# A change to a kernel

A Trainium2 kernel in Tile. Each change is traced through the code before it is run; then its result is given, and at the end why.

## The inputs

From the reference program:

~~~python
D_MODEL = 1024
BATCH = 1
SEQ = 512
DEPTH = 2
HEAD_DIM = 64
EPS = 1e-6
NEG_INF = -1e30
A_HEADS = 8
A_BRANCHES = ((128, 1), (512, 4), (2048, 16))
T5_BUCKETS = 32
T5_MAX_DIST = 1024
B_HEADS = 8
B_Q_RANK = 768
B_KV_RANK = 256
B_NOPE = 64
B_ROPE = 32
B_V = 64
ROPE_BASE = 10000.0
ATTN_BLOCK = 128
C_GROUPS = 8
C_GROUP_W = 64
C_CHUNK = 128
C_WIDTH = C_GROUPS * C_GROUP_W
D_HEADS = 8
GRID_W = 64
NA_ROWS = 8
NA_COLS = 16
FFN_HIDDEN = -(-8 * D_MODEL // (3 * 256)) * 256
A_WIDTH = A_HEADS * HEAD_DIM
D_WIDTH = D_HEADS * HEAD_DIM
EVEN_IN = 3 * A_WIDTH + B_Q_RANK + B_KV_RANK + B_ROPE
EVEN_MIX = A_WIDTH + B_HEADS * B_V
ODD_IN = 2 * C_WIDTH + 3 * D_WIDTH
ODD_MIX = C_WIDTH + D_WIDTH
N_EVEN = (DEPTH + 1) // 2
N_ODD = DEPTH // 2
DEPTH_2 = 1
HEAD_SIZE = 64
D_RWKV = D_MODEL
N_HEADS_RWKV = D_RWKV // HEAD_SIZE
DECAY_RANK = 64
AAA_RANK = 64
GATE_RANK = 128
VRES_RANK = 32
D_CONV = D_MODEL
CONV_WIDTH = 31
D_FF = 4 * D_MODEL
RMS_EPS = 1e-6
LN_EPS = 1e-5
DEPTH_3 = 1
def setup_inputs(seed=0):
    out = dict(first_inputs(seed))
    for name, value in second_inputs(seed + 1).items():
        if name != "x":
            out[name + "_2"] = value
    for name, value in third_inputs(seed + 2).items():
        if name != "x":
            out[name + "_3"] = value
    return out
def setup_inputs(seed=0):
    import zlib
    import numpy as np
    out = dict(_drawn_inputs(seed))
    spreads = {}
    factors = {'w_decay_up_2': 5.265,
     'k_k_2': 2.712,
     'gn_gain_2': 4.637,
     'gn_bias_2': 8.0,
     'conv_b_2': 8.0,
     'conv_ln_gain_2': 4.426,
     'conv_ln_bias_2': 8.0,
     'rel_bias_3': 6.65,
     'norm_mix_g_3': 3.576,
     'm_conv_w_3': 3.237,
     'm_conv_b_3': 200.0,
     'm_norm_g_3': 27.861,
     'da_lambda_3': 8.0,
     'da_norm_g_3': 25.915,
     'norm_ffn_g_3': 4.461,
     'ffn_conv_b_3': 4.79,
     'norm_ple_g_3': 200.0,
     'w_ple_gate_3': 28.744,
     'norm_final_g_3': 24.369,
     'p_3': 8.0,
     'w_ple_3': 8.0}
    for name, (base, spread) in spreads.items():
        noise = np.random.default_rng([zlib.crc32(name.encode()), seed]).standard_normal(out[name].shape)
        drawn = base * np.exp(spread * noise) if base else spread * noise
        out[name] = __import__('jax').numpy.asarray(drawn.astype(out[name].dtype))
    for name, factor in factors.items():
        out[name] = (out[name] * factor).astype(out[name].dtype)
    return out
~~~

## The kernel

This version passes the check below. Parts that the changes do not touch are left out, as marked.

~~~python
import math
from contextlib import ExitStack
import numpy as np
import concourse.bass as bass
import concourse.tile as tile
from concourse import mybir
F32 = mybir.dt.float32
F32R = mybir.dt.float32r
I32 = mybir.dt.int32
AF = mybir.ActivationFunctionType
ALU = mybir.AluOpType
AX = mybir.AxisListType
PSUM = bass.MemoryType.PSUM
T = 512
NB = 4
# ... lines 16 to 19 left out
class Prog:
    def __init__(self, tc, ctx, a, dbg=None):
# ... lines 22 to 28 left out
        self.sp = pool("small", bufs=2)
# ... lines 30 to 37 left out
        self.ones_r = self.cp.tile([128, 128], F32R, name="ones")
        nc.vector.tensor_scalar(out=self.ones_r, in0=self.ident, scalar1=0.0, scalar2=1.0, op0=ALU.mult, op1=ALU.add)
        self.ones = fr(self.ones_r)
# ... lines 41 to 50 left out
    def tmp(self, name, parts=128):
        return self.sp.tile([parts, T], F32, tag="tmp", name=name, bufs=3)
    def sq(self, name):
        return self.sp.tile([128, T], F32, tag="sq", name=name, bufs=2)
    def dump(self, name, ap_or_fn):
        if self.dbg is not None and name in self.dbg:
            ap_or_fn(self.dbg[name])
    def params(self, group, items):
# ... lines 59 to 62 left out
        stages = [self.tmp(f"parst_{group}{i}")[:, 0:128] for i in range(nt)]
# ... lines 64 to 83 left out
    def wsplit(self, n, width, loads, perm=None):
# ... lines 85 to 87 left out
        with self.tc.high_priority():
            raw = self.wp.tile([128, n, width], F32, tag="raw", name="raw")
            for dst, src in loads:
                nc.sync.dma_start(out=dst(raw), in_=src)
            for k in range(0, n, m):
                r = raw[:, k:min(n, k + m), :]
                hi = self.wp.tile([128, min(m, n - k), width], F32R, tag="whi", name="whi", bufs=4)
                lo = self.wp.tile([128, min(m, n - k), width], F32R, tag="wlo", name="wlo", bufs=4)
                parts.append((hi, lo))
# ... lines 97 to 102 left out
    def mm3(self, ps, whi, wlo, xhi, xlo, start, stop):
        nc = self.nc
        first = nc.tensor.matmul(ps, lhsT=whi, rhs=xhi, start=start, stop=False)
        nc.tensor.matmul(ps, lhsT=whi, rhs=xlo, start=False, stop=False)
        nc.tensor.matmul(ps, lhsT=wlo, rhs=xhi, start=False, stop=stop)
        return first
    def issue_after(self, ins, earlier):
        self.tc.add_manual_dep(ins.ins, earlier.ins.name,
                               mybir.DependencyInfo(mybir.DependencyClass.NoSync, mybir.DependencyReason.DATA),
                               reason="issue order")
    def queue_after_sum(self, ins, k):
        if self.norm_ins is not None and k == self.norm_k:
            self.issue_after(ins, self.norm_ins)
            self.norm_ins = None
    def slab(self, W, k0, n, ranges, perm=None):
        width = sum(w for _, w in ranges)
        loads, off = [], 0
        for c0, w in ranges:
            loads.append((lambda t, off=off, w=w: t[:, :, off:off + w],
# ... lines 122 to 124 left out
    def gemm_fm(self, W, kbase, act, groups, evac, perm=None):
        nk = len(act)
        for ranges, tiles in groups:
            pss = [self.pg.tile([128, T], F32, tag="g", name="psg") for _ in tiles]
            step = 2 * (T // sum(w for _, w in ranges)) if len(tiles) < 3 else 2
            for k0 in range(0, nk, step):
                n = min(step, nk - k0)
                w_of = self.slab(W, kbase + k0, n, ranges, perm)
                for mi, (_, off, w) in enumerate(tiles):
# ... lines 134 to 139 left out
            self.last_mm = i
            for mi, (tid, off, w) in enumerate(tiles):
# ... lines 142 to 162 left out
    def split(self, t, c, pool=None, tag="h", gain=None):
        nc = self.nc
        hi, lo = self.hbuf(c, pool, tag)
        if gain is None:
            nc.scalar.copy(hi, t)
            nc.vector.tensor_tensor(out=lo, in0=t, in1=fr(hi), op=ALU.subtract)
        else:
            nc.scalar.activation(out=hi, in_=t, func=AF.Copy, scale=gain)
            self.split_ins = nc.vector.scalar_tensor_tensor(out=lo, in0=t, scalar=gain, in1=fr(hi), op0=ALU.mult, op1=ALU.subtract)
        return hi, lo
    def sqadd(self, ss, t, c, scale=1.0):
        nc = self.nc
        if c == 0:
            nc.scalar.activation(out=ss, in_=t, func=AF.Square, scale=scale)
        else:
            sq = self.sq("sq")
            nc.scalar.activation(out=sq, in_=t, func=AF.Square, scale=scale)
            (nc.gpsimd if c < 4 else nc.vector).tensor_tensor(out=ss, in0=ss, in1=sq, op=ALU.add)
    def sumsq(self, tiles, scale=None, before=None):
        ss = self.sp.tile([128, T], F32, tag="ss", name="ss")
        last = self.sp.tile([128, T], F32, tag="RSTD", name="sql", bufs=2)
        n = len(tiles)
        for c in range(n):
            if before is not None:
                before(c)
        for c, t in enumerate(tiles):
            sc = scale(c) if scale else 1.0
            if c < n - 1:
                self.sqadd(ss, t, c, scale=sc)
            else:
                self.nc.scalar.activation(out=last, in_=t, func=AF.Square, scale=sc)
        return [ss, last]
    def colsum(self, sss, after=None):
        nc = self.nc
        sss = sss if isinstance(sss, list) else [sss]
        ps = self.ps("s", "ps_sum")
        for i, ss in enumerate(sss):
            for b in range(NB):
                first = i == 0 and b == 0
                self.sum_ins = nc.tensor.matmul(ps[:, 0:8] if first else ps[:, b * 2:b * 2 + 2],
                                                lhsT=ss[:, b * 128:(b + 1) * 128],
                                                rhs=self.one_z if first else self.ones[:, 0:2],
                                                start=first, stop=i == len(sss) - 1 and b == NB - 1)
                if after is not None:
# ... lines 207 to 223 left out
    def bcast(self, y, pool=None, tag="RSTD"):
        nc = self.nc
        yh = self.sp.tile([128, NB], F32R, tag="bc_h", name="bc_h")
        yl = self.sp.tile([128, NB], F32R, tag="bc_l", name="bc_l")
        nc.vector.tensor_copy(yh, y)
        nc.vector.tensor_tensor(out=yl, in0=y, in1=fr(yh), op=ALU.subtract)
        ps = self.ps("t", "ps_bc")
        for i, v in enumerate((yh, yl)):
            d = self.sp.tile([128, NB, 128], F32R, tag="sq", name="diag")
# ... lines 233 to 238 left out
    def rstd(self, ss, n, eps, bc=True, after=None):
        nc = self.nc
        s = self.colsum(ss, after)
        v = self.sp.tile([128, NB], F32, tag="rs_v", name="rs_v")
        nc.vector.tensor_scalar(out=v, in0=s, scalar1=1.0 / n, scalar2=eps, op0=ALU.mult, op1=ALU.add)
        y = self.rsqrt_col(v)
        return y, (self.bcast(y) if bc else None)
    def norm_in(self, gain):
        act = {}
        def before(c):
            act[c] = self.split(self.x[c], c, gain=self.col(gain[0], gain[1] + c))
        ss = self.sumsq(self.x, before=before)
        act = [act[c] for c in range(8)]
        y, R = self.rstd(ss, 1024, 1e-6)
        self.norm_ins = self.sum_ins
        return act, y, R
    def resid(self, tid, ps):
        self.nc.vector.tensor_tensor(out=self.x[tid], in0=self.x[tid], in1=ps, op=ALU.add)
    def load_x(self, src):
        nc = self.nc
        with self.tc.tile_pool(name="xload", bufs=1) as p:
# ... lines 260 to 271 left out
def fm_groups(c0, n, per=4, last=()):
    out, m = [], 0
    sizes = [per] * ((n - sum(last)) // per) + list(last)
    for k in sizes:
        out.append(([(c0 + m * 128, k * 128)], [(m + i, i * 128, 128) for i in range(k)]))
        m += k
    return out
class Block1:
# ... lines 280 to 283 left out
    def attend(self, scores, bias, vt, odd, po):
        nc = self.nc
        PT = self.app.tile([128, NB, T], F32, tag="PT", name="PT", bufs=2)
        for qb in range(NB):
# ... lines 288 to 292 left out
            if bias is not None:
                nc.vector.tensor_tensor_reduce(out=p, in0=ps, in1=bias(qb), scale=1.0, scalar=3.0e38,
                                               op0=ALU.add, op1=ALU.min, accum_out=mn)
                nc.scalar.activation(out=p, in_=p, func=AF.Exp, scale=-1.0, bias=mn, accum_out=den)
            else:
                nc.vector.tensor_reduce(out=mn, in_=ps, axis=AX.X, op=ALU.min)
                nc.scalar.activation(out=p, in_=ps, func=AF.Exp, scale=-1.0, bias=mn, accum_out=den)
# ... lines 300 to 302 left out
            else:
                nc.scalar.activation(out=p, in_=p, func=AF.Copy, scale=den)
# ... lines 305 to 315 left out
    def evac_v(self, v, y):
        nc = self.nc
        def f(b, ps, c0=0):
            nc.scalar.activation(out=v[:, b, c0:c0 + ps.shape[-1]], in_=ps, func=AF.Copy, scale=y[:, b:b + 1])
        return f
    def toeplitz_table(self, tab, onehot, add, nh, name):
# ... lines 322 to 326 left out
        for c in range(0, n, T):
            w = min(T, n - c)
            oh, ad, o = self.tmp("oh")[0:32, 0:w], self.tmp("ad")[0:nh, 0:w], self.tmp("o")[0:nh, 0:w]
# ... lines 330 to 348 left out
    def layer0(self):
        nc, a, tc = self.nc, self.a, self.tc
        with ExitStack() as st:
# ... lines 352 to 376 left out
            ssq = self.sp.tile([128, T], F32, tag="ss", name="ssq")
            sskv = self.sp.tile([128, T], F32, tag="ss", name="sskv")
            cq, kpe = {}, {}
            def ev_c(m, ps):
                if m == 8:
                    t = self.tmp("kpe")
# ... lines 383 to 385 left out
                t = self.tmp("cq")
# ... lines 387 to 394 left out
            gr.append(([(2560, 32)], [(8, 0, 32)]))
# ... lines 396 to 414 left out
            def ev_uq(tid, ps):
# ... lines 416 to 422 left out
                sh = self.tmp("rsh")
                nc.scalar.copy(sh, ps)
                t = self.tmp("rt")
                nc.vector.tensor_tensor(out=t, in0=ps, in1=CR, op=ALU.mult)
                sw = self.tmp("rsw")
# ... lines 428 to 474 left out
            self.gemm_fm(a["ev_w_out"][0], 4, [mix[4 + i] for i in range(4)], fm_groups(0, 8, last=LAST), self.resid)
    def rope(self, t, C, S):
        nc = self.nc
        sw = self.tmp("kswap")[64:96, :]
# ... lines 479 to 484 left out
    def ffn_swiglu(self, layer, extra=None):
# ... lines 486 to 488 left out
        with self.tc.tile_pool(name="ffn", bufs=1) as fp:
            if extra is not None:
                extra = extra(fp)
            for c0, n in ((0, 12), (12, 10)):
                hid = {}
                part = {}
                def ev(tid, ps):
# ... lines 496 to 498 left out
                    if kind == "g":
                        nc.scalar.activation(out=t, in_=t, func=AF.Silu)
                        part[c] = t
                        if extra is not None and c % 4 == 0:
# ... lines 503 to 507 left out
                for c in range(0, n, 2):
                    f = (c0 + c) * 128
                    groups.append(([(f, 256), (2816 + f, 256)],
                                   [(("g", c), 0, 128), (("g", c + 1), 128, 128), (("u", c), 256, 128), (("u", c + 1), 384, 128)]))
                self.gemm_fm(Wgu, 0, act, groups, ev)
                self.gemm_fm(Wd, c0, [hid[c] for c in range(n)], fm_groups(0, 8, last=LAST if c0 else ()), self.resid)
    def layer1(self):
        nc, a, tc = self.nc, self.a, self.tc
        with tc.tile_pool(name="rpb", bufs=1) as p:
# ... lines 517 to 525 left out
        with ExitStack() as st:
# ... lines 527 to 546 left out
            def ev_vs(b, ps):
                nc.scalar.activation(out=v[:, b, :], in_=ps, func=AF.Gelu_apprx_tanh, scale=y[:, b:b + 1])
# ... lines 549 to 577 left out
            Rn = self.tmp("Rn")
# ... lines 579 to 585 left out
            def ev_u(m, ps):
                t = self.tmp("nu")
# ... lines 588 to 593 left out
            for m in range(4):
# ... lines 595 to 600 left out
                t = self.tmp("sg")
# ... lines 602 to 610 left out
            for h in range(8):
# ... lines 612 to 623 left out
                for cb, s0 in enumerate((0, 8, 24, 32)):
# ... lines 625 to 630 left out
                    nc.vector.tensor_tensor_reduce(out=p, in0=ps[:, 0:256], in1=B[:, (cb + 1) // 2 if cb < 3 else 2].rearrange("p a m -> p (a m)"),
                                                   scale=1.0, scalar=3.0e38, op0=ALU.add, op1=ALU.min, accum_out=mn)
                    nc.scalar.activation(out=p, in_=p, func=AF.Exp, scale=-1.0, bias=mn, accum_out=den)
# ... lines 634 to 636 left out
                    else:
                        nc.scalar.activation(out=p, in_=p, func=AF.Copy, scale=den)
# ... lines 639 to 656 left out
            self.gemm_fm(a["od_w_out"][0], 4, [mix[4 + i] for i in range(4)], fm_groups(0, 8, last=LAST), self.resid)
class Block2:
# ... lines 659 to 682 left out
    def modulated(self, R, A, sh):
        nc = self.nc
        act = []
        for c in range(8):
            t = self.tmp("h")
            hi, lo = self.hbuf(c)
            nc.vector.scalar_tensor_tensor(out=t, in0=self.x[c], scalar=A[:, c:c + 1], in1=R, op0=ALU.mult, op1=ALU.mult)
            nc.scalar.activation(out=hi, in_=t, func=AF.Identity, bias=sh[:, c:c + 1])
            self.split_ins = nc.vector.scalar_tensor_tensor(out=lo, in0=t, scalar=sh[:, c:c + 1], in1=fr(hi),
                                                            op0=ALU.add, op1=ALU.subtract)
            act.append((hi, lo))
        return act
    def double_norm(self, gain, eps1, eps2):
        nc = self.nc
        gq = self.sp.tile([128, 8, 2], F32, tag="gq", name="gq", bufs=1)
        nc.vector.tensor_copy(gq[:, :, 0], self.ones[:, 0:8])
        g = self.col(gain, 0, 8)
        nc.vector.tensor_tensor(out=gq[:, :, 1], in0=g, in1=g, op=ALU.mult)
        gq0 = self.sp.tile([128, 8], F32, tag="gq0", name="gq0", bufs=1)
        nc.vector.memset(gq0, 0.0)
        nc.vector.tensor_copy(gq0[:, 0:2], gq[:, 0, :])
        ps = self.ps("s", "ps_sum2")
        with self.tc.high_priority():
            for c in range(8):
                sq = self.tmp("sqn")
                nc.scalar.activation(out=sq, in_=self.x[c], func=AF.Square)
                for b in range(NB):
                    first = c == 0 and b == 0
                    nc.tensor.matmul(ps[:, 0:8] if first else ps[:, b * 2:b * 2 + 2],
                                     lhsT=sq[:, b * 128:(b + 1) * 128], rhs=gq0 if first else gq[:, c, :],
                                     start=first, stop=c == 7 and b == NB - 1)
        sums = ps[:, 0:8].rearrange("p (b c) -> p b c", c=2)
        v = self.sp.tile([128, NB, 2], F32, tag="rs_v2", name="rs_v2", bufs=1)
        nc.vector.tensor_scalar(out=v, in0=sums, scalar1=1.0 / 1024, scalar2=eps1, op0=ALU.mult, op1=ALU.add)
        v2 = self.sp.tile([128, NB], F32, tag="rs_v", name="rs_v2")
        nc.vector.tensor_scalar(out=v2, in0=v[:, :, 1], scalar1=-eps1, scalar2=None, op0=ALU.add)
        nc.vector.scalar_tensor_tensor(out=v2, in0=v[:, :, 0], scalar=eps2, in1=v2, op0=ALU.mult, op1=ALU.add)
        def y1(after):
            w = self.sp.tile([128, NB], F32, tag="rs_v", name="rs_v1")
            self.issue_after(nc.vector.tensor_copy(w, v[:, :, 0]), after)
            return self.rsqrt_col(w)
        return self.rsqrt_col(v2), y1
    def block2(self, R12, y1):
# ... lines 726 to 728 left out
        y_d = tc.dram_tile([8, 128, T], F32, name="dram_y")
        glo_d = tc.dram_tile([128, T], F32, name="dram_glo")
        g_d = tc.dram_tile([16, 128, T], F32, name="dram_gates")
# ... lines 732 to 736 left out
        with ExitStack() as st:
            self.psum_phase(st, {"p": 2, "st": 1, "y": 1}, {"s": "p", "t": "p", "i": "y"})
            R1 = self.bcast(y1(self.split_ins))
            for c in range(8):
                nc.vector.scalar_tensor_tensor(out=self.x[c], in0=self.x[c], scalar=self.col("final_gain", c), in1=R1,
                                               op0=ALU.mult, op1=ALU.mult)
                nc.sync.dma_start(out=x_d[c], in_=self.x[c])
            self.dump("x1", lambda d: [nc.sync.dma_start(out=d[i], in_=self.x[i]) for i in range(8)])
            rst = ExitStack()
            rp = rst.enter_context(tc.tile_pool(name="rwkv", bufs=1))
            self.rp = rp
            low = {}
            self.mu1 = rp.tile([128, 26], F32, name="mu1")
            nc.vector.tensor_scalar(out=self.mu1, in0=self.col("mu_shift_2", 0, 26), scalar1=-1.0, scalar2=1.0,
                                    op0=ALU.mult, op1=ALU.add)
            self.nka = rp.tile([128, 8], F32, name="nka")
            nc.vector.tensor_scalar(out=self.nka, in0=self.col("k_a_2", 0, 8), scalar1=-1.0, scalar2=None, op0=ALU.mult)
            def ev_low(m, ps):
                xs = self.shift(ps, 24 + m, self.tmp("xs_low"))
                if m == 0:
                    tw = rp.tile([128, T], F32, tag="tw", name="tw")
                    alo = rp.tile([128, T], F32, tag="alo", name="alo")
                    nc.scalar.activation(out=tw[0:64, :], in_=xs[0:64, :], func=AF.Tanh)
                    nc.gpsimd.memset(tw[64:128, :], 0.0)
                    nc.gpsimd.memset(tw[64:65, :], 1.0)
                    nc.gpsimd.memset(alo[0:64, :], 0.0)
                    nc.scalar.copy(alo[64:128, :], xs[64:128, :])
                    low["w"], low["a"] = tw, alo
# ... lines 765 to 781 left out
            self.zK = [rp.tile([128, 8, 128], F32, tag=f"zK{i}", name=f"zK{i}") for i in range(2)]
            for t in self.zV + self.zD + self.zK:
# ... lines 784 to 786 left out
            def wide_out(ks, last=()):
                gm = self.mod[:, 16:24]
                def res(tid, ps):
                    x = self.x[tid]
                    if last:
# ... lines 792 to 794 left out
                self.gemm_fm(a["w_out_2"][0], ks[0], [actm[k] for k in ks], fm_groups(0, 8, last=last), res)
            def y_buf(c):
                if c < 2:
                    if c == 0:
                        low["y"] = rp.tile([128, 4, T], F32R, tag="MLR", name="ya01", bufs=2)
                    return low["y"][:, 2 * c, :], low["y"][:, 2 * c + 1, :]
                if c < 5:
                    t = rp.tile([128, 2, T], F32R, tag=("ar", "KB", "VU")[c - 2], name="ya", bufs=2)
                    return t[:, 0, :], t[:, 1, :]
                tag, n = ("rot", 6) if c < 7 else ("ct", 2)
                return [rp.tile([128, T], F32R, tag=tag, name="ya", bufs=n) for _ in range(2)]
            def y_glo():
                gl = rp.tile([128, T], F32, tag="glu", name="glow", bufs=3)
                nc.sync.dma_start(out=gl, in_=glo_d)
# ... lines 809 to 827 stand in the diff
                    hi, lo = y_buf(c)
                    nc.scalar.copy(hi, gt)
                    nc.vector.tensor_tensor(out=lo, in0=gt, in1=fr(hi), op=ALU.subtract)
                    actm[c] = (hi, lo)
            def reload_x():
                for c in range(8):
                    if c < 4:
                        if c % 2 == 0:
                            xt = rp.tile([128, 2, T], F32, tag=f"zK{c // 2}", name="xt")
                        self.x[c] = xt[:, c % 2, :]
                    else:
                        self.x[c] = rp.tile([128, T], F32, tag=("tw", "alo", "E", "kE")[c - 4], name="xt")
# ... lines 840 to 843 left out
            def filler(f):
                with tc.high_priority(offset=self.fill_offset):
                    if f[0] == "c":
                        self.conv_tiles(W, act, int(f[1]), int(f[2]), z)
                    elif f[0] == "g":
                        self.gate_tiles(W, act, int(f[1]), int(f[2]), g_d)
                    elif f[0] == "m":
                        for c in range(int(f[1]), int(f[1]) + int(f[2])):
                            gt = self.tmp("gz")
                            nc.sync.dma_start(out=gt, in_=g_d[8 + c])
                            nc.gpsimd.tensor_tensor(out=z[c], in0=z[c], in1=gt, op=ALU.mult)
                    elif f[0] == "h":
                        self.gate_tiles(W, act, 8 + int(f[1]), int(f[2]), g_d)
                    elif f[0] == "z":
                        self.gate_tiles(W, act, 8 + int(f[1]), int(f[2]), None, z)
                    elif f[0] == "l":
                        self.last_mm = None
                    else:
# ... lines 862 to 868 stand in the diff
            self.rwkv_invert(P)
            for f in order[0].split():
                filler(f)
            for p in range(8):
                low["y7"] = self.rwkv_steps(P, y_d)
                if p < 7:
                    P = self.rwkv_prep(W, act, p + 1, low)
                    self.rwkv_invert(P)
                for f in order[p + 1].split():
# ... lines 878 to 880 left out
    def shift(self, ps, mcol, out):
        nc = self.nc
        pp = self.rp.tile([128, T + 1], F32, tag="pp", name="pp", bufs=1)
        nc.gpsimd.memset(pp[:, 0:1], 0.0)
        nc.scalar.activation(out=pp[:, 1:T + 1], in_=ps, func=AF.Copy, scale=self.col("mu_shift_2", mcol))
        nc.vector.scalar_tensor_tensor(out=out, in0=ps, scalar=self.mu1[:, mcol:mcol + 1], in1=pp[:, 0:T],
# ... lines 887 to 889 left out
        return self.rp.tile([128, T], F32, tag="rot", name=name, bufs=6)
# ... lines 891 to 893 left out
    def rwkv_prep(self, W, act, p, low):
        nc, a, tc, rp = self.nc, self.a, self.tc, self.rp
# ... lines 896 to 906 left out
        ps = self.psp("ps_w")
        for b in range(NB):
            nc.tensor.matmul(ps[:, b * 128:(b + 1) * 128], lhsT=low["w"][:, b * 128:(b + 1) * 128], rhs=WD,
# ... lines 910 to 912 left out
        ps = self.psp("ps_a")
        nc.tensor.matmul(ps, lhsT=WA, rhs=low["a"], start=True, stop=True)
        at = self.rot("a")
        nc.scalar.activation(out=at, in_=ps, func=AF.Sigmoid, bias=self.col("a0_2", p))
        ps = self.psp("ps_cum")
# ... lines 918 to 920 left out
        E = rp.tile([128, 8, 65], F32, tag="E", name="E")
        nc.gpsimd.memset(E[:, :, 0:1], 1.0)
        nc.scalar.activation(out=E[:, :, 1:65], in_=c8(ps), func=AF.Exp)
        Ei = self.rot("Ei")
        nc.scalar.activation(out=Ei, in_=ps, func=AF.Exp, scale=-1.0)
        GC = rp.tile([128, 8], F32, tag="GC", name="GC", bufs=2)
        nc.vector.tensor_copy(GC, E[:, :, 64])
# ... lines 928 to 933 left out
        nc.scalar.activation(out=kk, in_=k, func=AF.Copy, scale=self.col("k_k_2", p))
        sq = self.rp.tile([128, T], F32, tag="ct", name="kksq", bufs=2)
        nc.scalar.activation(out=sq, in_=k, func=AF.Square, scale=self.col("k_k_2", p))
        ps = self.psp("ps_kn")
        for b in range(NB):
            nc.tensor.matmul(ps[:, b * 2:b * 2 + 2], lhsT=sq[:, b * 128:(b + 1) * 128], rhs=self.bones[:, 0:128:64],
# ... lines 940 to 945 left out
        nc.scalar.activation(out=t, in_=at, func=AF.Identity, scale=self.col("k_a_2", p), bias=self.nka[:, p:p + 1])
        nc.vector.scalar_tensor_tensor(out=k, in0=t, scalar=1.0, in1=k, op0=ALU.add, op1=ALU.mult)
        nc.scalar.copy(c8(sq), y8.unsqueeze(2).to_broadcast([128, 8, 64]))
        ps = self.psp("ps_kt")
        for b in range(NB):
            nc.tensor.transpose(ps[:, b * 128:(b + 1) * 128], sq[:, b * 128:(b + 1) * 128], self.ident)
        nc.vector.tensor_tensor(out=kk, in0=kk, in1=ps, op=ALU.mult)
        ar = rp.tile([128, 8, 2, 64], F32, tag="ar", name="ar", bufs=2)
        nc.vector.scalar_tensor_tensor(out=ar[:, :, 0, :], in0=c8(kk), scalar=-1.0, in1=E[:, :, 0:64],
                                       op0=ALU.mult, op1=ALU.mult)
        nc.vector.tensor_tensor(out=ar[:, :, 1, :], in0=c8(r), in1=E[:, :, 1:65], op=ALU.mult)
        nc.gpsimd.tensor_tensor(out=kk, in0=kk, in1=at, op=ALU.mult)
        kE = rp.tile([128, 8, 128], F32, tag="kE", name="kE")
        nc.vector.tensor_tensor(out=kE[:, :, 0:64], in0=c8(k), in1=c8(Ei), op=ALU.mult)
        nc.vector.tensor_tensor(out=kE[:, :, 64:128], in0=c8(kk), in1=c8(Ei), op=ALU.mult)
        MLR = rp.tile([128, 2, 8, 2, 64], F32, tag="MLR", name="MLR", bufs=2)
        ML, MR = MLR[:, :, :, 0, :], MLR[:, :, :, 1, :]
        for e in range(2):
            es = slice(64 * e, 64 * e + 64)
            kz = self.zK[e]
            nc.scalar.copy(kz[es], kE[es])
# ... lines 967 to 977 left out
        nc.gpsimd.tensor_tensor(out=kE, in0=kE, in1=GC.unsqueeze(2).to_broadcast([128, 8, 128]), op=ALU.mult)
        KB = rp.tile([128, 8, 128], F32, tag="KB", name="KB", bufs=2)
        for c0 in (0, 4):
            ps = self.psp("ps_kb")
            for c in range(4):
                nc.tensor.transpose(ps[:, c * 128:(c + 1) * 128], kE[:, c0 + c, :], self.ident)
# ... lines 984 to 986 left out
        for c0 in (0, 4):
# ... lines 988 to 992 left out
        ps = self.psp("ps_bon")
        nc.tensor.matmul(ps, lhsT=self.bones, rhs=t, start=True, stop=True)
        bon = self.sp.tile([128, T], F32, tag="RSTD", name="bon", bufs=2) if p % 3 == 2 else self.rp.tile([128, T], F32, tag="bon", name="bon", bufs=2)
# ... lines 996 to 999 left out
    def rwkv_invert(self, P):
        nc, tc, rp, p = self.nc, self.tc, self.rp, P["p"]
        L = rp.tile([128, 32, 32], F32, tag="uL", name="uL")
# ... lines 1003 to 1010 left out
        tm = rp.tile([128, 576], F32, tag="uT", name="uT")
# ... lines 1012 to 1053 left out
        ps = self.ps("i", "ps_D")
# ... lines 1055 to 1058 left out
        ps = self.ps("i", "ps_T")
# ... lines 1060 to 1066 left out
        ps = self.ps("i", "ps_X")
# ... lines 1068 to 1075 left out
    def rwkv_steps(self, P, y_d):
        nc, rp, p = self.nc, self.rp, P["p"]
# ... lines 1078 to 1114 left out
        sq = rp.tile([128, 64], F32, tag="ysq", name="ysq")
        for i in range(8):
            nc.scalar.activation(out=sq, in_=yv[:, i], func=AF.Square, bias=m8[:, i:i + 1], accum_out=v8[:, i:i + 1])
# ... lines 1118 to 1120 left out
        for i in range(8):
            nc.scalar.activation(out=yv[:, i], in_=yv[:, i], func=AF.Identity, scale=rs[:, i:i + 1], bias=m8[:, i:i + 1])
        ps = self.ps("y", "ps_yt")
# ... lines 1124 to 1128 left out
        if p < 7:
            nc.sync.dma_start(out=y_d[p], in_=y2)
        return y2
    def conv_tiles(self, W, act, c, n, z):
        nc, rp = self.nc, self.rp
        sg = {}
        def ev(tid, ps):
# ... lines 1136 to 1144 left out
            nc.scalar.activation(out=z[i], in_=g[:, 0:T], func=AF.Identity, scale=cw(0), bias=self.col("conv_b_2", i))
# ... lines 1146 to 1150 left out
            if i == 0:
                self.zsum = self.sp.tile([128, T], F32, tag="ss", name="zs")
            elif i == 1:
# ... lines 1154 to 1161 left out
    def gate_tiles(self, W, act, g, n, g_d, z=None):
        nc = self.nc
        def ev(m, ps):
            t = self.tmp("gs")
            nc.scalar.activation(out=t, in_=ps, func=AF.Sigmoid)
            if z is None:
                nc.sync.dma_start(out=g_d[g + m], in_=t)
# ... lines 1169 to 1172 left out
    def conv_mean(self, z):
        nc = self.nc
        m = self.sp.tile([128, NB], F32, tag="rs_v", name="zm")
        nc.vector.tensor_scalar(out=m, in0=self.colsum(self.zsum, self.last_mm), scalar1=1.0 / 1024, scalar2=None, op0=ALU.mult)
        M = self.bcast(m)
        self.zsum = self.sp.tile([128, T], F32, tag="ss", name="zss")
# ... lines 1179 to 1181 left out
    def conv_norm(self, z):
        nc = self.nc
        _, R = self.rstd(self.zsum, 1024, 1e-5, after=self.last_mm)
        for c in range(8):
            nc.vector.tensor_tensor(out=z[c], in0=z[c], in1=R, op=ALU.mult)
            nc.scalar.activation(out=z[c], in_=z[c], func=AF.Silu, scale=self.col("conv_ln_gain_2", c),
                                 bias=self.col("conv_ln_bias_2", c))
        self.dump("yb", lambda d: [nc.sync.dma_start(out=d[i], in_=z[i]) for i in range(8)])
    def ffn_relu2(self):
        nc, a = self.nc, self.a
        y, R = self.rstd(self.sumsq(self.x), 1024, 1e-6)
# ... lines 1193 to 1200 left out
        with self.tc.tile_pool(name="ffn2", bufs=1) as fp:
            for c0, n in ((0, 12), (12, 12), (24, 8)):
# ... lines 1203 to 1209 left out
                self.gemm_fm(a["w_ff_out_2"][0], c0, [hid[c] for c in range(n)], fm_groups(0, 8, last=LAST if c0 == 24 else ()), res)
class Block3:
    def lam(self):
        nc, a = self.nc, self.a
        lv = self.tmp("lv")[:, 0:256].rearrange("p (a b) -> p a b", a=4)
        nc.scalar.dma_start(out=lv.rearrange("p a b -> p (a b)"),
                            in_=a["da_lambda_3"].rearrange("o a b -> o (a b)").to_broadcast([128, 256]))
        pr = self.tmp("lvp")[:, 0:128].rearrange("p (a b) -> p a b", a=2)
# ... lines 1218 to 1225 left out
    def conv_taps(self, ps, R, name, wcol, bcol, taps, out, bufs=2):
        nc = self.nc
        pp = self.qp.tile([128, T + taps - 1], F32, tag=name, name=name, bufs=bufs)
        nc.gpsimd.memset(pp[:, 0:taps - 1], 0.0)
        nc.vector.tensor_tensor(out=pp[:, taps - 1:], in0=ps, in1=R, op=ALU.mult)
        nc.scalar.activation(out=out, in_=pp[:, 0:T], func=AF.Identity, scale=wcol(0), bias=bcol)
        for j in range(1, taps):
            nc.vector.scalar_tensor_tensor(out=out, in0=pp[:, j:j + T], scalar=wcol(j), in1=out, op0=ALU.mult, op1=ALU.add)
    def block3_mix(self):
        nc, a, tc = self.nc, self.a, self.tc
        W = a["w_in_3"][0]
        g_d = tc.dram_tile([16, 128, T], F32, name="dram_gates3")
# ... lines 1238 to 1249 left out
        with ExitStack() as st:
# ... lines 1251 to 1261 left out
            gt = {}
            def ev_if(m, ps):
                t = self.tmp("mif")
# ... lines 1265 to 1273 left out
                gt["if"] = ift
# ... lines 1275 to 1282 left out
            def ev_mv(b, ps):
                nc.scalar.activation(out=mv[:, b, :, 0:128], in_=ps.rearrange("p (h d) -> p h d", h=4), func=AF.Copy,
                                     scale=y12[:, b:b + 1])
# ... lines 1286 to 1292 left out
            def ev_g(m, ps):
                t = self.tmp("gs3")
                nc.vector.tensor_tensor(out=t, in0=ps, in1=R12, op=ALU.mult)
                nc.scalar.activation(out=t, in_=t, func=AF.Sigmoid)
                nc.gpsimd.dma_start(out=g_d[m], in_=t)
# ... lines 1298 to 1300 left out
            self.mlstm_gates(gt)
# ... lines 1302 to 1309 left out
            for i, f in enumerate(["q", "k", "v", "0", "1 2", "3", "", ""]):
                if i < 4:
                    hms.append(self.mlstm_head(i, gt, qk, mv, mo))
                else:
                    hds.append(self.diff_head(i - 4, tabD, qz, kt, dv, nlam))
# ... lines 1315 to 1321 left out
        with tc.tile_pool(name="b3m", bufs=1) as mp:
            mixed = {}
            hold = {}
            def ev_br(tid, ps):
                k, c = tid
                g = mp.tile([128, T], F32, tag="g" + k, name="g" + k, bufs=3)
                nc.sync.dma_start(out=g, in_=g_d[c + (8 if k == "b" else 0)])
# ... lines 1329 to 1339 left out
            self.gemm_fm(a["w_out_3"][0], 0, [mixed[c] for c in range(8)], fm_groups(0, 8, last=LAST), self.resid)
    def mlstm_gates(self, gt):
        nc, a, ap = self.nc, self.a, self.ap
        ift = gt["if"]
# ... lines 1344 to 1347 left out
        nc.scalar.activation(out=t, in_=t, func=AF.Exp, scale=-1.0)
# ... lines 1349 to 1354 left out
        gt["causal"] = causal
        ps = self.ps("s", "ps_cs")
        lf2 = lf.rearrange("p b h -> p (b h)")
        nc.tensor.matmul(ps[:, 0:16], lhsT=triu, rhs=lf2, start=True, stop=True)
        nc.tensor.matmul(ps[:, 16:32], lhsT=self.ones, rhs=lf2, start=True, stop=True)
# ... lines 1360 to 1369 left out
        for h in range(4):
            XB = self.bcast(x[:, :, h], ap, "XB")
            for i in range(NB):
                w = 128 * (i + 1)
                j = self.sq("cm")
# ... lines 1375 to 1385 left out
        nc.scalar.activation(out=em, in_=em, func=AF.Exp, scale=-1.0)
        gt.update(x=x, mx=mx, em=em)
    def mlstm_head(self, h, gt, qk, mv, mo):
        nc, ap = self.nc, self.ap
        MB = self.bcast(gt["mx"][:, :, h], ap, "XB")
        ws = []
        for j in range(NB):
            w = T - 128 * j
            D = ap.tile([128, T], F32, tag="P", name="mD", bufs=6)
            nc.vector.tensor_tensor(out=D[:, 0:128], in0=MB[:, 128 * j:128 * j + 128], in1=gt["causal"][:, 1, :], op=ALU.add)
            nc.scalar.activation(out=D[:, 0:128], in_=D[:, 0:128], func=AF.Exp, scale=-1.0, bias=gt["x"][:, j, h:h + 1])
            if j < NB - 1:
                nc.scalar.activation(out=D[:, 128:w], in_=MB[:, 128 * (j + 1):], func=AF.Exp, scale=-1.0, bias=gt["x"][:, j, h:h + 1])
# ... lines 1399 to 1401 left out
            ws.append(D)
        o = self.ap.tile([128, T], F32, tag="ho", name="hm_tm", bufs=2)
        pt = self.ps("o", "ps_hmt")
        for i in range(NB):
# ... lines 1406 to 1412 left out
            nc.vector.tensor_tensor(out=c[:, 0:1], in0=c[:, 0:1], in1=gt["em"][:, i, h:h + 1], op=ALU.max)
# ... lines 1414 to 1420 left out
    def head_norm(self, ov, c):
        nc = self.nc
        sq = self.sq("hsq")[:, 0:128]
        nc.scalar.activation(out=sq, in_=ov, func=AF.Square, accum_out=c[:, 1:2])
# ... lines 1425 to 1427 left out
    def diff_head(self, h, tab, qz, kt, dv, nlam):
# ... lines 1429 to 1436 left out
        for i in range(NB):
            w = 128 * (i + 1)
            pr = []
            for e in range(2):
# ... lines 1441 to 1445 left out
                nc.vector.tensor_tensor_reduce(out=p[:, 0:w], in0=ps[:, 0:w], in1=Th[:, 384 - 128 * i:512], scale=1.0, scalar=3.0e38,
                                               op0=ALU.add, op1=ALU.min, accum_out=mn)
                nc.scalar.activation(out=p[:, 0:w], in_=p[:, 0:w], func=AF.Exp, scale=-1.0, bias=mn, accum_out=den)
# ... lines 1449 to 1451 left out
                pr.append((p, den))
# ... lines 1453 to 1472 left out
    def ffn_conv(self):
        nc, a = self.nc, self.a
        act, y, R = self.norm_in(("norm_ffn_g_3", 0))
        with self.tc.tile_pool(name="ffn3", bufs=1) as fp:
            self.qp = fp
            for c0, n in ((0, 12), (12, 10)):
# ... lines 1479 to 1492 left out
                for c in range(0, n, 2):
                    f = (c0 + c) * 128
                    groups.append(([(2816 + f, 256), (f, 256)],
                                   [(("g", c), 0, 128), (("g", c + 1), 128, 128), (("u", c), 256, 128), (("u", c + 1), 384, 128)]))
                self.gemm_fm(a["w_up_3"][0], 0, act, groups, ev)
                self.gemm_fm(a["w_down_3"][0], c0, [hid[c] for c in range(n)], fm_groups(0, 8, last=LAST if c0 else ()), self.resid)
    def ple_in(self, pp):
        nc, a = self.nc, self.a
        pt = pp.tile([128, NB, 256], F32, name="p3")
        nc.scalar.dma_start(out=pt, in_=a["p_3"][0, 0].rearrange("(b p) d -> p b d", p=128))
        pact = []
        for c in range(2):
# ... lines 1505 to 1507 left out
            t = self.tmp("pT")
            nc.vector.tensor_copy(t, ps)
            pact.append(self.split(t, c, pp, "p"))
        return pact
    def ple(self, pp, pact):
        nc, a = self.nc, self.a
        pl = [pp.tile([128, T], F32, name=f"pl{c}") for c in range(8)]
# ... lines 1515 to 1518 left out
        def ev_g(m, ps):
            t = self.tmp("pg")
# ... lines 1521 to 1524 left out
        self.gemm_fm(a["w_ple_gate_3"][0], 0, act, fm_groups(0, 8, last=LAST), ev_g)
    def finish(self, dst):
        nc = self.nc
        with self.tc.tile_pool(name="fin", bufs=1) as fp:
            xg, tr = [], {}
            for c in range(8):
                t = fp.tile([128, T], F32, name=f"xg{c}")
                nc.scalar.activation(out=t, in_=self.x[c], func=AF.Copy, scale=self.col("norm_final_g_3", c))
                xg.append(t)
            y, _ = self.rstd(self.sumsq(self.x), 1024, 1e-6, bc=False)
# ... lines 1535 to 1541 left out
            for c0 in (0, 4):
                for b in range(NB):
                    s = slice(c0 * 128, c0 * 128 + T)
                    if b % 2:
                        nc.scalar.activation(out=o[b][:, s], in_=tr[b, c0], func=AF.Copy, scale=y[:, b:b + 1])
# ... lines 1547 to 1549 left out
def constants():
# ... lines 1551 to 1585 left out
    k["k_bones"] = np.kron(np.eye(2), np.ones((64, 64))).astype(np.float32)
# ... lines 1587 to 1617 left out
class Net(Prog, Block1, Block2, Block3):
    def par(self, group, names):
        items = []
        for n in names:
# ... lines 1622 to 1625 left out
            elif k == 3:
                ap = ap.rearrange("a b c -> (a b c)")
            items.append((n, ap, int(np.prod(ap.shape)) // 128))
        self.params(group, items)
    def run(self, out):
# ... lines 1631 to 1643 left out
        with ExitStack() as st:
# ... lines 1645 to 1648 left out
            pp = st.enter_context(self.tc.tile_pool(name="ple", bufs=1))
            pact = self.ple_in(pp)
# ... lines 1651 to 1669 left out
~~~

## The check

Each version is built for the chip and then run in the instruction-level simulator with its race detector on. The run must end, and the outputs must be finite and agree with the reference within bounds. A version can fail by a data race, a semaphore race, a deadlock, NaN or inf, wrong values, a read of memory that it has not written, or a refusal by the build. The simulator fills memory that was never written with NaN and refuses most reads of bytes that still belong to an earlier tile. Tile gives a tile its slot at its first write; tiles of one tag take their slots in the order in which the code first writes them, while other ready work may be reordered; a deadlock over slots is found when the kernel is built.

## Change 1, to the kernel above

~~~diff
--- before.py
+++ after.py
@@ -809,19 +809,32 @@
                 low["glo"] = [rp.tile([128, T], F32R, tag="glu", name="glo", bufs=3) for _ in range(2)]
                 nc.scalar.copy(low["glo"][0], gl)
                 nc.vector.tensor_tensor(out=low["glo"][1], in0=gl, in1=fr(low["glo"][0]), op=ALU.subtract)
+            def y_load(c):
+                if c == 0:
+                    low["zK"] = [rp.tile([128, 2, T], F32, tag=f"zK{i}", name="yl") for i in range(2)]
+                if c == 4:
+                    low["uL"] = rp.tile([128, 2, T], F32, tag="uL", name="yl")
+                if c < 4:
+                    gt, tag = low["zK"][c // 2][:, c % 2, :], ("tw", "alo", "E", "kE")[c]
+                elif c < 6:
+                    gt, tag = low["uL"][:, c % 2, :], ("pp", "uT")[c - 4]
+                else:
+                    gt, tag = self.tmp("gt"), None
+                nc.sync.dma_start(out=gt, in_=g_d[c])
+                yt = low["y7"]
+                if c < 7:
+                    yt = rp.tile([128, T], F32, tag=tag, name="yl") if tag else self.tmp("yt")
+                    nc.sync.dma_start(out=yt, in_=y_d[c])
+                return gt, yt
             def y_gate(c0, n):
                 glo = low["glo"]
+                yl = {c: y_load(c) for c in range(c0, c0 + n)}
                 w_of = self.slab(a["w_gate_up_2"][0], 0, 1, [(c0 * 128, n * 128)])
                 for c in range(c0, c0 + n):
                     ps = self.pg.tile([128, T], F32, tag="g", name="psg")
                     s = slice((c - c0) * 128, (c - c0 + 1) * 128)
                     self.mm3(ps, *[w[:, s] for w in w_of(0)], glo[0], glo[1], True, True)
-                    gt = self.tmp("gt")
-                    nc.sync.dma_start(out=gt, in_=g_d[c])
-                    yt = low["y7"]
-                    if c < 7:
-                        yt = self.tmp("yt")
-                        nc.sync.dma_start(out=yt, in_=y_d[c])
+                    gt, yt = yl[c]
                     nc.vector.scalar_tensor_tensor(out=gt, in0=yt, scalar=self.col("gn_bias_2", c), in1=gt,
                                                    op0=ALU.add, op1=ALU.mult)
                     nc.vector.tensor_tensor(out=gt, in0=gt, in1=ps, op=ALU.mult)
@@ -862,7 +875,7 @@
                         {"n": lambda: self.conv_mean(z), "n2": lambda: self.conv_norm(z), "x": reload_x, "s": split_z, "w": lambda: wide_out(range(8, 16), LAST),
                          "ya": lambda: (y_glo(), y_gate(0, 4)), "yb": lambda: y_gate(4, 3),
                          "y7": lambda: (y_gate(7, 1), wide_out([7])), "yw": lambda: wide_out(range(7))}[f]()
-            order = ["c01", "c12 g01", "c31 g11", "c41", "c51 g22", "c62 g42", "g61 h01", "g71 n h12 h32 h53 x ya n2 m08 yb s", "yw y7 w"]
+            order = ["c01", "c12", "c31 g02", "c42", "g22", "c62 g42", "g61 h01", "g71 n h12 h33 h62 x ya yb n2 m08 s", "yw y7 w"]
             self.lo_on = "vpp"
             self.n_psp = 0
             P = self.rwkv_prep(W, act, 0, low)
~~~

### Trace

1. Hunks, in diff order.
 - Hunk 1a adds `y_load(c)`. It issues the loads of `g_d[c]` and `y_d[c]` into tiles of pool `rp` with tags `zK0`, `zK1`, `tw`, `alo`, `E`, `kE`, `uL`, `pp`, `uT`, and into `tmp` for c = 6 and 7.
 - Hunk 1b makes `y_gate` call `y_load` for all its c before the slab and the matmuls. The in-loop `tmp` loads go, and `gt, yt = yl[c]` replaces them.
 - Hunk 2 rewrites `order`. The conv, g and h fillers are regrouped, and `yb` moves ahead of `n2 m08`.

2. Does the new `order` still cover every tile once?
 - Conv: `c01` gives 0, `c12` gives 1 and 2, `c31` gives 3, `c42` gives 4 and 5, `c62` gives 6 and 7.
 - g: `g02` 0-1, `g22` 2-3, `g42` 4-5, `g61` 6, `g71` 7.
 - h: `h01` 0, `h12` 1-2, `h33` 3-5, `h62` 6-7.
 - There are still nine strings, so `order[0]` and `order[p + 1]` for p = 0..7 index 0 to 8. `n` still follows conv tile 7, and `m08` still follows h tile 7. Coverage is complete.

3. Are the gates written to DRAM before they are read? `gate_tiles` writes `g_d[g + m]` for 0..7 by the `g71` filler, which precedes `ya` in the same string. `y_d[p]` is written in `rwkv_steps` for p < 7, and c = 7 takes `low["y7"]`, set just before the fillers of `order[8]` run. `y_load` runs for c = 0..3 in `ya`, 4..6 in `yb`, 7 in `y7`. So `low["zK"]` is set at c = 0 before c = 1..3 use it, and `low["uL"]` at c = 4 before c = 5. Each name has its writer first.

4. Do the new tiles fit their slots?
 - `zK0`/`zK1`: [128, 2, 512] F32 is 4096 bytes per partition, and the existing tile [128, 8, 128] is also 4096.
 - `uL`: 4096 against 32·32·4 = 4096.
 - `pp`: 2048 against 513·4 = 2052.
 - `uT`: 2048 against 576·4 = 2304.
 - `E`: 2048 against 8·65·4 = 2080.
 - `kE`: 2048 against 4096.
 - `tw` and `alo`: 2048 each.
 No slot grows, so space raises no refusal.

5. Operands: the loads are DMAs between DRAM and SBUF, F32 to F32, on `nc.sync`. The Vector multiply reads `gt` from SBUF and one PSUM tensor, `ps`, which is within the PSUM page of the Trainium skill: at most one PSUM tensor input. Nothing illegal appears there.

6. Who owns the borrowed slots when `y_load` writes them? Pool `rp` has `bufs=1`, and the tags `zK0`, `zK1`, `tw`, `alo`, `E`, `kE` are printed without their own `bufs`, so each has one slot. Earlier users from `rwkv_prep` (E, kE, the zK pair) and `ev_low` (tw, alo) have their last use at p = 7, before the last two strings finish. Those tenants can leave.
 The next tenant matters. The string is now `"g71 n h12 h33 h62 x ya yb n2 m08 s"`, and `x` runs `reload_x` before `ya`. There:
 - c = 0, 1: `xt = rp.tile([128, 2, T], F32, tag=f"zK{c // 2}", name="xt")`, tag `zK0`, with `self.x[0]` and `self.x[1]` its halves;
 - c = 2, 3: tag `zK1`;
 - c = 4..7: `tag=("tw", "alo", "E", "kE")[c - 4]`.
 These are exactly the six tags that `y_load` takes for c = 0..3. The lines that fill `self.x` (840 to 843) are left out, but the tiles are allocated to be the residual and come first in code order.

7. Can the x tiles be released before the `ya` loads? A slot comes free only after all accessors of its tile. The x tiles are accessed in `wide_out`, whose `res` does `x = self.x[tid]`. It is called by `yw`, `y7` and `w`, all in `order[8]`, after `ya` in the code. The body of `res` is partly left out (792 to 794), but it takes `x` together with the gain `gm` and the group's result, and `gemm_fm` calls it as evacuation of that result.

8. Trace the first trip: `ya` runs `y_glo()`, then `y_gate(0, 4)`.
 - `y_load(0)` creates the `zK0` tile "yl" and the `zK1` tile "yl", then issues `nc.sync.dma_start(out=gt, in_=g_d[0])` into `zK0`.
 - That first write needs `zK0`'s single slot, which holds `xt` (x[0], x[1]).
 - `xt` is freed after `res(0)` and `res(1)` in `yw`, `y7` and `w`.
 - `yw` is `wide_out(range(7))`, whose matmuls use `actm[0]`..`actm[6]`.
 - `actm[0] = (hi, lo)` is made by `nc.scalar.copy(hi, gt)`, after the Vector ops on `gt` of c = 0.
 - That `gt` is the tile waiting for `zK0`.
 So the load waits for `res`, `res` waits for the matmuls, the matmuls wait for `actm[0]`, and `actm[0]` waits for the load.

9. Could reordering break the loop? Tiles of one tag are first written in code order, so "yl" cannot go ahead of `xt` in `zK0`. The remaining edges are data dependencies. The same loop stands for `yt` of c = 0 in `tw` (x[4]), and for c = 1, 2, 3 in `alo`, `E`, `kE`. Middle trip c = 2 uses `zK1` against x[2], x[3]: the same.

10. Could x be overwritten silently instead? Semaphores and slots are Tile's, and the release depends on every accessor, so a stale read or wrong value is not reached; the slot is never granted.

11. Remaining places. For c = 4, 5 the tags `uL`, `pp`, `uT` have tenants in `rwkv_invert` and `shift` whose printed uses precede. For c = 6, `gt` and `yt` take two of three `tmp` slots, both consumed inside `y_gate(4, 3)`. `yb` before `n2` leaves `y_buf` tags unchanged. None of these adds a second fault.

12. Weighing: the cycle over the one-slot tags `zK0`, `zK1`, `tw`, `alo`, `E`, `kE` holds on every schedule and is met during slot allocation, ahead of any simulated value. The hidden lines of `reload_x` and `res` leave a small doubt. The forecast is a slot deadlock found when the kernel is built.

Verdict before the run: it deadlocks (chance of passing: 4 in 100).

### Result

The version deadlocked.

~~~text
DeadlockException: Deadlock detected!
Tile yl_16804 (needed by I-16805, InstDMACopy from kernel.py::827) is waiting for a slot of tag 'tw' of pool 'rwkv' (bufs=1); all of that tag's slots are held by xt_16787.
Tile yl_16807 (needed by I-16808, InstDMACopy from kernel.py::827) is waiting for a slot of tag 'alo' of pool 'rwkv' (bufs=1); all of that tag's slots are held by xt_16789.
Tile yl_16810 (needed by I-16811, InstDMACopy from kernel.py::827) is waiting for a slot of tag 'E' of pool 'rwkv' (bufs=1); all of that tag's slots are held by xt_16791.
Tile yl_16801 (needed by I-16803, InstDMACopy from kernel.py::823) is waiting for a slot of tag 'zK0' of pool 'rwkv' (bufs=1); all of that tag's slots are held by xt_16781.
Tile yl_16802 (needed by I-16809, InstDMACopy from kernel.py::823) is waiting for a slot of tag 'zK1' of pool 'rwkv' (bufs=1); all of that tag's slots are held by xt_16784.
Tile yl_16813 (needed by I-16814, InstDMACopy from kernel.py::827) is waiting for a slot of tag 'kE' of pool 'rwkv' (bufs=1); all of that tag's slots are held by xt_16793.
Tile raw_17305 (needed by I-17306, InstDMACopy from kernel.py::91) is waiting for a slot of tag 'raw' (without tag= or offset=, a tile's tag is its name) of pool 'weights' (bufs=2); all of that tag's slots are held by raw_17237, raw_17271.
Tile psg_16873 (needed by I-16874, InstMatmult from kernel.py::105) is waiting for a slot of tag 'g' of pool 'psg' (bufs=4); all of that tag's slots are held by psg_16821, psg_16830, psg_16838, psg_16847.
Tile whi_17243 (needed by I-17245, InstTensorCopy from kernel.py::100) is waiting for a slot of tag 'whi' (without tag= or offset=, a tile's tag is its name) of pool 'weights' (bufs=4); all of that tag's slots are held by whi_16869, whi_17205, whi_17209, whi_17239.
Tile parst_C0_17827 (needed by I-17831, InstDMACopy from kernel.py::74) is waiting for a slot of tag 'tmp' of pool 'small' (bufs=3); all of that tag's slots are held by gt_16863, gt_17455, parst_C2_17829.
[cut]
~~~

## Trying a fix

Steps 6 to 8 found it: xt_16781 to xt_16793 hold `zK0`, `zK1`, `tw`, `alo`, `E`, `kE`, while lines 823 and 827 wait for them. The message is cut. Filler `x` must follow `ya`, so that the short-lived loads come first.

~~~diff
--- before.py
+++ after.py
@@ -876,5 +876,5 @@
                          "ya": lambda: (y_glo(), y_gate(0, 4)), "yb": lambda: y_gate(4, 3),
                          "y7": lambda: (y_gate(7, 1), wide_out([7])), "yw": lambda: wide_out(range(7))}[f]()
-            order = ["c01", "c12", "c31 g02", "c42", "g22", "c62 g42", "g61 h01", "g71 n h12 h33 h62 x ya yb n2 m08 s", "yw y7 w"]
+            order = ["c01", "c12", "c31 g02", "c42", "g22", "c62 g42", "g61 h01", "g71 n h12 h33 h62 ya x yb n2 m08 s", "yw y7 w"]
             self.lo_on = "vpp"
             self.n_psp = 0
~~~

The `yl` tiles now precede `xt` in all six tags and end inside `y_gate(0, 4)`, which needs no residual. The `xt` tiles then stay until `wide_out` in the last string. `yb` uses none of these tags. No tile grows and coverage is unchanged. The remaining risk is left-out code: a late reader of `uL`, `uT` or `pp`, or a use of `self.x` before the reload. Neither looks likely, so a pass is expected. Chance of passing: 88 in 100.

The patched version passed the check.

The pass confirms that putting `x` behind `ya` breaks the slot cycle; it runs `x` ahead of `yb` and does not test `x` after `yb`, and the patched version was not run on a chip. The patch cures the fault for the check and keeps `y_load`, its tags and the regrouped fillers. It gives up reloading the residual ahead of the `ya` gating, since each `xt` now waits until the `yl` tile in its slot has had its last use.

## Why change 1 failed

Deciding rule, from the section on the check: tiles of one tag are first written in the order in which the code writes them, and a deadlock over slots is found when the kernel is built. A one-slot tag therefore cannot pass to a later tile on which the last reader of its present tile depends. Before the change `x` also ran ahead of `ya`, safely, because `gt` and `yt` were loaded into `tmp`.

On a chip. The build stops while the instructions are being ordered, so no program exists and nothing reaches a chip.

The trace in hindsight. Steps 6 to 8 hold and decided the case.

Step 6 left open how the left-out lines of `reload_x` fill the tiles, and step 7 rested on part of `res`. The message confirms that `xt` tiles held the six slots. It does not print how `res` uses `x`, so that part stays an inference from `x = self.x[tid]`.

The trace named no second fault, and the pass of the patched version showed none.

To carry over. When a change puts new tiles on borrowed tags, or changes the order in which tiles of a tag are written, list the tiles of those tags in code order. Check that no use of a tile whose slot must come free depends on the tile that waits for that slot.
